# A change to a kernel

A Trainium2 kernel in raw Bass. Each change is traced through the code before it is run; then its result is given, and at the end why.

## The inputs

From the reference program:

~~~python
D_MODEL = 1024
BATCH = 1
SEQ = 1024
DEPTH = 1
DEC_BATCH = 8
DEC_SEQ = 4
PAST_LEN = 1024
PAGE_SIZE = 128
D_MIX = D_MODEL
MLA_HEADS = 8
QK_NOPE_DIM = 64
QK_ROPE_DIM = 32
QK_HEAD_DIM = QK_NOPE_DIM + QK_ROPE_DIM
V_HEAD_DIM = 64
Q_LORA_RANK = 256
KV_LORA_RANK = 128
MLA_WIDTH = MLA_HEADS * V_HEAD_DIM
RET_HEADS = 8
RET_DK = 64
RET_DV = 64
RET_WIDTH = RET_HEADS * RET_DV
RET_CHUNK = 128
ROPE_THETA = 10000.0
QUERY_BLOCK = 128
IN_SIZES = (Q_LORA_RANK, KV_LORA_RANK, QK_ROPE_DIM, RET_HEADS * RET_DK, RET_HEADS * RET_DK, RET_HEADS * RET_DV, RET_WIDTH)
D_IN = sum(IN_SIZES)
PEER_KEYS = 128
PEER_EXPERTS = PEER_KEYS * PEER_KEYS
PEER_HEADS = 8
PEER_QDIM = 256
PEER_TOPK = 16
PEER_BLOCK = 256
EPS = 1e-6
kernel_name = "hymba_mla_retnet_peer_step"
_drawn_inputs = setup_inputs
def setup_inputs(seed: int = 0) -> dict:
    key = jax.random.key(seed)
    ks = jax.random.split(key, 24)
    n_pages = PAST_LEN // PAGE_SIZE
    n_used = DEC_BATCH * n_pages
    n_pool = n_used + n_used // 4
    def nrm(k, shape, scale):
        return jax.random.normal(k, shape, jnp.float32) * scale
    def gain(k, shape):
        return 1.0 + 0.02 * jax.random.normal(k, shape, jnp.float32)
    page_table = jax.random.permutation(ks[0], n_pool)[:n_used].reshape(DEC_BATCH, n_pages).astype(jnp.int32)
    return {
        'x_prompt': nrm(ks[1], (BATCH, SEQ, D_MODEL), 1.0),
        'x_sample': nrm(ks[2], (DEC_BATCH, DEC_SEQ, D_MODEL), 1.0),
        'cache_kv_latent': nrm(ks[3], (DEPTH, n_pool, PAGE_SIZE, KV_LORA_RANK), 1.0),
        'cache_k_rope': nrm(ks[4], (DEPTH, n_pool, PAGE_SIZE, QK_ROPE_DIM), 1.0),
        'state_ret': nrm(ks[5], (DEPTH, DEC_BATCH, RET_HEADS, RET_DK, RET_DV), 0.5),
        'page_table': page_table,
        'attn_norm_w': gain(ks[6], (DEPTH, D_MODEL)),
        'w_in': nrm(ks[7], (DEPTH, D_MODEL, D_IN), D_MODEL ** -0.5),
        'q_a_norm_w': gain(ks[8], (DEPTH, Q_LORA_RANK)),
        'w_uq': nrm(ks[9], (DEPTH, Q_LORA_RANK, MLA_HEADS * QK_HEAD_DIM), Q_LORA_RANK ** -0.5),
        'q_norm_w': gain(ks[10], (DEPTH, QK_HEAD_DIM)),
        'kv_a_norm_w': gain(ks[11], (DEPTH, KV_LORA_RANK)),
        'w_ukv': nrm(ks[12], (DEPTH, KV_LORA_RANK, MLA_HEADS * (QK_NOPE_DIM + V_HEAD_DIM)), KV_LORA_RANK ** -0.5),
        'k_norm_w': gain(ks[13], (DEPTH, QK_HEAD_DIM)),
        'ret_norm_w': gain(ks[14], (DEPTH, RET_WIDTH)),
        'w_o': nrm(ks[15], (DEPTH, D_MIX, D_MODEL), D_MIX ** -0.5),
        'ffn_norm_w': gain(ks[16], (DEPTH, D_MODEL)),
        'w_peer_q': nrm(ks[17], (DEPTH, D_MODEL, PEER_HEADS * PEER_QDIM), D_MODEL ** -0.5),
        'peer_sub_keys1': nrm(ks[18], (DEPTH, PEER_KEYS, PEER_QDIM // 2), (PEER_QDIM // 2) ** -0.5),
        'peer_sub_keys2': nrm(ks[19], (DEPTH, PEER_KEYS, PEER_QDIM // 2), (PEER_QDIM // 2) ** -0.5),
        'peer_u': nrm(ks[20], (DEPTH, PEER_EXPERTS, D_MODEL), D_MODEL ** -0.5),
        'peer_v': nrm(ks[21], (DEPTH, PEER_EXPERTS, D_MODEL), 0.3),
    }
def setup_inputs(seed=0):
    import zlib
    import numpy as np
    out = dict(_drawn_inputs(seed))
    spreads = {}
    factors = {'q_a_norm_w': 8.0,
     'q_norm_w': 7.205,
     'k_norm_w': 8.0,
     'ret_norm_w': 3.692,
     'ffn_norm_w': 2.708}
    for name, (base, spread) in spreads.items():
        noise = np.random.default_rng([zlib.crc32(name.encode()), seed]).standard_normal(out[name].shape)
        drawn = base * np.exp(spread * noise) if base else spread * noise
        out[name] = __import__('jax').numpy.asarray(drawn.astype(out[name].dtype))
    for name, factor in factors.items():
        out[name] = (out[name] * factor).astype(out[name].dtype)
    return out
~~~

## The kernel

This version passes the check below. Parts that the changes do not touch are left out, as marked.

~~~python
from contextlib import ExitStack
import concourse.bass as bass
from concourse import mybir
ALU = mybir.AluOpType
ACT = mybir.ActivationFunctionType
F32 = mybir.dt.float32
I32 = mybir.dt.int32
U32 = mybir.dt.uint32
AX_X = mybir.AxisListType.X
P = 128
D = 1024
DC = D // P
TILES = 8
ST = 32
SEQS, STEPS = 8, 4
PAGES = 8
H = 8
NOPE, ROPE = 64, 32
QK = NOPE + ROPE
QR, KVR = 256, 128
LAT = QR + KVR + ROPE
K = 16
SLOTS = H * K
GROUPS, GS = 4, 32
U_RING, V_RING = 8, 9
PIECE = 256
N_IN, N_LAT, N_O, N_PQ = 10, 2, 4, 8
O_0 = N_IN + N_LAT
PQ_0 = O_0 + N_O
PIECES = PQ_0 + N_PQ
S_TILE = 1
B_TILES = (2, 3)
EPS = 1e-6
SCALE = QK ** -0.5
LOWEST = -3.0e38
class Steps:
    def __init__(self, eng, sem):
        self.eng, self.sem, self.n, self.last = eng, sem, 0, None
    def done(self, instruction):
        instruction.then_inc(self.sem, 1)
        self.n += 1
        self.last = (self.sem, self.n)
    def raises(self, instruction, sem, value):
        instruction.then_inc(sem, 1)
        self.last = (sem, value)
    def wait(self, behind=0):
        if self.last is None:
            return
        sem, value = self.last
        if behind:
            assert sem is self.sem
            if value > behind:
                self.eng.wait_ge(sem, value - behind)
        else:
            self.eng.wait_ge(sem, value)
    def close(self):
        self.wait()
# ... lines 58 to 61 left out
def piece_order():
    order = []
# ... lines 64 to 85 stand in the diff
                        attn_w, weights, qa_w, q_w, kva_w, w_ukT, k_w, ret_w,
                        ffn_w, keys1T, keys2T, up_rows, down_rows,
# ... lines 88 to 92 left out
    with ExitStack() as ctx:
        mix_rows = nc.dram_tensor("mix_rows", (ST, D), F32).ap()
        def sb(name, shape, dt=F32):
            return ctx.enter_context(nc.sbuf_tensor(name, shape, dt))
        def sem(name):
            return ctx.enter_context(nc.semaphore(name))
        ps = ctx.enter_context(nc.psum_tensor("ps", [P, 8, 512], F32))
        acc = ps[:, 0:2, :]
        def bank(i, n=P, w=512):
            return ps[0:n, 2 + i, 0:w]
        ident = sb("ident", [P, P])
        attn_wc = sb("attn_wc", [P, DC])
# ... lines 105 to 116 left out
        resid = sb("resid", [P, D])
        rope_t = sb("rope_t", [P, 192])
        table = sb("table", [P, D])
        wbuf = sb("wbuf", [P, 2, DC, PIECE])
        xT = sb("xT", [P, DC, P])
        mix = sb("mix", [P, D])
        ss = sb("ss", [P, 4])
        lat = sb("lat", [P, LAT])
# ... lines 125 to 129 left out
        rq = qT[:, 0:4, :].rearrange("p h q -> p (h q)")
        rk = qT[:, 4:8, :].rearrange("p h q -> p (h q)")
        rv = sb("rv", [P, 512])
        th = sb("th", [P, 512])
        R = sb("R", [P, 4, 64])
        root_x = sb("root_x", [P, 16])
# ... lines 136 to 153 left out
        junk = arena[:, 3072:4096]
# ... lines 155 to 198 left out
        spare_k = kT[:, :, 512:1024]
        spare_v = vN[:, 4:8, :].rearrange("p t c -> p (t c)")
        def of_s(t, one, other):
            return one if t == TILES else other
        QT = spare_v[:, 0:256].rearrange("p (b h s) -> p b h s", b=SEQS, h=H)
        QPC = spare_v[:, 256:512]
# ... lines 205 to 214 left out
        x_s = spare_v[0:ST, 1024:2048]
        Rs = spare_k[:, 0:4, :].rearrange("p r (b v) -> p r b v", b=SEQS)
        wkT = spare_k[:, 4, :].rearrange("p (r l) -> p r l", r=4)
        rope_s = spare_k[:, 5, 0:192]
        cross_s = spare_k[:, 5, 192:256].rearrange("p (h b) -> p h b", h=H)
        same_s = spare_k[:, 5, 256:264]
        dec_state_s = spare_k[:, 5, 264:268]
# ... lines 222 to 227 stand in the diff
        osq_s = x_s[:, 512:1024]
        qflat = qT[:, :, :].rearrange("p h q -> p (h q)")
# ... lines 230 to 235 left out
        kpT = rv[:, :].rearrange("p (b c) -> p b c", b=2)
        kp, kpt = th[:, 0:256], th[:, 256:512]
        rpages = xT[:, 0:4].rearrange("p c q -> p (c q)").rearrange("p (j c) -> p j c", j=PAGES)
        cnew = xT[0:STEPS, 4:8]
        QPT = h_cur[:, :].rearrange("p (q b h s) -> p q b h s", q=4, b=SEQS, h=H)
# ... lines 241 to 257 left out
        piece_done = sem("piece_done")
        vec = sem("vector_steps")
        act_s = sem("scalar_steps")
        squares = sem("squares")
        wide_ready = sem("wide_ready")
        turned = sem("turned")
        xT_a = sem("xT_a")
        xT_b = sem("xT_b")
# ... lines 266 to 269 left out
        th_ready = sem("th_ready")
        rg_ready = sem("rg_ready")
        rotated = sem("rotated")
# ... lines 273 to 318 left out
        y_stored = sem("y_stored")
        R_stored = sem("R_stored")
# ... lines 321 to 326 stand in the diff
        s_pages_in = sem("s_pages_in")
        raw_taken = sem("raw_taken")
# ... lines 329 to 367 left out
        PROJECT = [3, 3, 3, 3, 3, 5]
        QKV = [3, 2, 3, 3, 2, 2]
# ... lines 370 to 376 stand in the diff
        PEER = [[2, 2], [2, 2], [2, 1], [2, 2], [2, 2], [1, 2], [2, 2], [1, 2], [2, 2]]
        TURN_OVER = 4
        def sites():
            bounds = []
            for t in range(TILES + 1):
                at = (t - 1) * SLOTS + sum(sum(two) for two in PEER[TURN_OVER:])
                if t < TILES:
                    sizes = FRONTS[t]
# ... lines 385 to 387 left out
                for n in sizes + before + after:
                    at += n
                    bounds.append(max(at, 0))
            assert at == SLOTS * TILES + GS, at
# ... lines 392 to 407 left out
        def _(sp):
            def load_tile(t):
                if t:
                    sp.wait_ge(h_moved, t)
                    sp.wait_ge(wide_ready, wide_no(t - 1, 2))
                if t == TILES:
                    sp.dma_start(resid[0:ST], x_sample).then_inc(tile_in, 16)
                    sp.wait_ge(s_mix_out, 16 * 2)
                    sp.dma_start(mix[0:ST], mix_rows).then_inc(s_mix_in, 16)
                    return
                sp.dma_start(resid[:], x_prompt[t * P:(t + 1) * P, :]).then_inc(tile_in, 16)
                sp.dma_start(rope_t[:], rope_rows[t * P:(t + 1) * P, :]).then_inc(tile_in, 16)
                sp.dma_start(table[:], decay_in).then_inc(tile_in, 16)
            def load_piece(t, w):
                at = PIECE_AT[t, w]
                if at >= 2:
                    sp.wait_ge(piece_done, at - 1)
                n = {N_IN: 2 * 768, N_IN + 1: 2 * 512}.get(w, DC * PIECE)
                sp.dma_start(piece_of(t, w)[:, 0:n], weights[w][:, 0:n]).then_inc(w_in_buf[at % 2], 16)
            def store_latents(t, latent, pe, n):
                sp.wait_ge(lat_ready, in_order(t) + 1)
                sp.dma_start(latent, latn[0:n, QR:QR + KVR]).then_inc(lat_stored, 16)
                sp.dma_start(pe, lat[0:n, QR + KVR:LAT]).then_inc(lat_stored, 16)
            def load_mask(t):
                sp.wait_ge(inner_ready, in_order(t) + 1)
                sp.dma_start(table[:, 0:(t + 1) * P], mask_rows[:, (TILES - 1 - t) * P:TILES * P]).then_inc(mask_in, 16)
# ... lines 434 to 448 stand in the diff
                load_piece(t, O_0)
                if t == B_TILES[0]:
                    load_piece(t, O_0 + 1)
# ... lines 452 to 454 left out
                if t != B_TILES[0]:
                    load_piece(t, O_0 + 1)
                if t == S_TILE:
# ... lines 458 to 462 left out
                    sp.wait_ge(s_mla_taken, 1)
                    sp.dma_start(mix_rows[:, 0:512], mla_s).then_inc(s_mix_out, 16)
# ... lines 465 to 470 stand in the diff
                        load_pages(B_TILES.index(t + 1), w - PQ_0 - 2)
            def store_y(t):
# ... lines 473 to 480 left out
            def page_no(b, j):
                return sp.value_load(ptab[0:1, b * PAGES + j:b * PAGES + j + 1], min_val=0, max_val=cache_latent.shape[0] - 1)
# ... lines 483 to 501 left out
            def load_sample(i):
                if i == 0:
                    for dst, src in ((x_s, x_sample), (rope_s[0:ST], rope_rows[TILES * P:TILES * P + ST, :]), (wkT, w_ukT),
                                     (cross_s[0:ST], s_decay_cross), (same_s[0:ST], s_same),
                                     (dec_state_s, s_decay_state), (dec_k_s[0:ST], s_decay_k),
                                     (dec_in_s[0:ST], s_decay_in), (mask4, mask_new)):
                        sp.dma_start(dst, src).then_inc(s_const_in, 16)
                else:
                    for b in range(SEQS):
                        sp.dma_start(Rs[:, i - 1, b, :], state[b, 2 * i - 2:2 * i].rearrange("h k v -> (h k) v")).then_inc(s_state_in, 16)
            def load_pages_tables(i):
                sp.wait_ge(scores_ready, H * B_TILES[i] + 5)
                sp.dma_start(rpages, rope_pages).then_inc(s_pages_in, 16)
                sp.wait_ge(lat_stored, 32 * (S_TILE + 2))
# ... lines 516 to 518 left out
            def store_states():
# ... lines 520 to 524 left out
                sp.dma_start(mix_rows[:, 512:1024], th[0:ST]).then_inc(s_mix_out, 16)
            load_tile(0)
            for dst, src in ((ident, eye), (attn_wc, attn_w)):
                sp.dma_start(dst[:], src).then_inc(first_in, 16)
            for w in range(2):
                load_piece(0, w)
            for dst, src in ((kva_wb, kva_w.partition_broadcast(P)), (qa_wc, qa_w),
# ... lines 532 to 535 left out
                sp.dma_start(dst[:], src).then_inc(const_in, 16)
# ... lines 537 to 551 left out
        def _(pool):
# ... lines 553 to 564 left out
            def v_rows(t, g, j):
# ... lines 566 to 568 left out
                at = g * GS + (j if t == TILES else (j % 4) * 8 + j // 4)
# ... lines 570 to 586 left out
        def _(pe):
# ... lines 588 to 595 left out
            def v_round(t, g, r):
# ... lines 597 to 601 left out
                for half in range(2):
                    for c in range(4):
                        v = t * SLOTS + g * GS + 4 * r + c
                        at = (4 * r + c if t == TILES else 8 * c + r) * GS
                        if half == 0:
                            pe.wait_ge(v_in[v % V_RING], 16 * (v // V_RING + 1))
                        mm = pe.matmul(acc[32 * c:32 * c + 32, half, :], (Zs if t == TILES else Z)[:, at:at + GS],
                                       v_ring[:, v % V_RING, half * 512:(half + 1) * 512], start=False, stop=last)
# ... lines 610 to 617 stand in the diff
                    mm = pe.transpose(ps[:, 2 + c // 4, (c % 4) * P:(c % 4) * P + n],
                                      src[0:n, c * P:(c + 1) * P], ident[0:n, 0:n])
                mm.then_inc(turned, 1)
# ... lines 621 to 641 stand in the diff
                        slots()
                    if w == 5:
                        latents(t, n)
            def project(t, w, n):
                cols = LAT - PIECE if w == 1 else PIECE
# ... lines 647 to 652 stand in the diff
            def weights_landed(t, w):
# ... lines 654 to 659 stand in the diff
                for g, b in ((0, 2), (1, 1)):
                    for c in range(2):
                        mm = pe.matmul(bank(b, n, 384), latT[:, c, 0:n], uq[:, c, g * 384:(g + 1) * 384],
                                       start=(c == 0), stop=(c == 1))
                mm.then_inc(piece_done, 1)
            def heads_turn(t):
                pe.wait_ge(qk_ready, t + 1)
                pe.wait_ge(inner_ready, in_order(t) + 1)
                pe.wait_ge(R_ready, t + 2)
                for h in range(H):
                    mm = pe.transpose(ps[0:QK, 2 + (0, 5)[h // 4], (h % 4) * P:(h % 4 + 1) * P], qbuf[:, h, :], ident[:])
                mm.then_inc(qT_ps, 1)
                for h in range(H):
                    mm = pe.transpose(ps[0:QK, 2 + (3, 4)[h // 4], (h % 4) * P:(h % 4 + 1) * P], kbuf[:, h, :], ident[:])
# ... lines 674 to 679 left out
            def retention_inner(t, n):
                pe.wait_ge(rT_ready, in_order(t) + 1)
# ... lines 682 to 687 left out
            def retention_out(t, n):
                pe.wait_ge(inner_ready, in_order(t) + 1)
# ... lines 690 to 693 left out
            def qkv_and_retention(t, slots):
                queries(t, P)
                weights_landed(t, N_IN + 1)
                pe.wait_ge(rotated, in_order(t) + 1)
# ... lines 698 to 700 left out
                mm.then_inc(kv_ps if t in B_TILES else piece_done, 1)
                slots()
                pe.wait_ge(rg_ready, in_order(t) + 1)
# ... lines 704 to 725 left out
            def attention(t, s):
                if s < H:
                    if s == 0:
                        pe.wait_ge(o_taken, in_order(t) + 1)
# ... lines 730 to 767 left out
            def peer(t, s, n, slots):
# ... lines 769 to 771 left out
                for j in range(2):
                    if s < H:
# ... lines 774 to 778 left out
                        if j == 1:
                            mm.then_inc(piece_done, 1)
# ... lines 781 to 825 left out
            def page_scores(b, frees_piece):
# ... lines 827 to 831 left out
                for j in range(PAGES + 1):
# ... lines 833 to 837 left out
                    if frees_piece and j == 0:
                        mm.then_inc(piece_done, 1)
                    mm = pe.matmul(ps[0:n, 5, j * 32:(j + 1) * 32], k, qr.rearrange("p h s -> p (h s)"), start=False, stop=True)
                mm.then_inc(sT_ps, 1)
            def batch_softmax(i, slots):
# ... lines 843 to 846 left out
                pe.transpose(ps[:, 5, 304:304 + STEPS], sT[0:STEPS, PAGES].rearrange("p b c -> p (b c)"),
                             ident[0:STEPS, 0:STEPS]).then_inc(s_ps, 1)
# ... lines 849 to 852 left out
                pe.transpose(ps[0:STEPS, 5, 0:P], prob[:, 1024:1028], ident[:]).then_inc(s_pT_ps, 1)
# ... lines 854 to 866 left out
                pe.transpose(ps[:, 5, 2 * P:3 * P], ol[:, :], ident[:]).then_inc(s_oT_ps, 1)
            def sample_batch(i, slots):
# ... lines 869 to 871 left out
                pe.wait_ge(wide_ready, wide_no(t, 1))
# ... lines 873 to 883 left out
                if i == 1:
# ... lines 885 to 887 left out
                    mm.then_inc(piece_done, 1)
                    pe.wait_ge(s_mla_taken, 1)
# ... lines 890 to 896 stand in the diff
                pe.wait_ge(s_q_ready, 1)
                for r in range(4):
                    pe.transpose(ps[:, 2, r * 32:(r + 1) * 32], mix_s[0:n, r * P:(r + 1) * P], ident[0:n, 0:n])
                for h in range(H):
                    pe.transpose(ps[:, 3, h * 32:(h + 1) * 32], qp4[0:n, h * P:(h + 1) * P], ident[0:n, 0:n])
                pe.transpose(ps[0:64, 4, 0:32], kp2n[0:n, :], ident[0:n, 0:n]).then_inc(s_q_ps, 1)
# ... lines 903 to 927 left out
                for h in range(H):
# ... lines 929 to 932 left out
                    if h == 0:
                        pe.wait_ge(inner_ready, in_order(t) + 1)
# ... lines 935 to 938 left out
                pe.wait_ge(o_taken, in_order(t) + 1)
# ... lines 940 to 966 left out
        def _(act):
            own = Steps(act, act_s)
            def gelu(t, g):
                act.wait_ge(dot_done, t * SLOTS + (g + 1) * GS)
                at = slice(g * GS, (g + 1) * GS)
                act.activation(gelus[:, at], dots[:, at], ACT.Gelu).then_inc(gelu_done, 1)
# ... lines 973 to 987 left out
            def put_y(t):
# ... lines 989 to 991 left out
                own.wait()
# ... lines 993 to 1001 left out
            def turned_copy(t, j, n, scale):
                act.wait_ge(turned, turn_no(t, j))
                own.wait()
                if scale is None:
                    src = bank(1).rearrange("p (c q) -> p c q", c=4)[:, :, 0:n]
                    own.raises(act.activation(xT[:, 4:8, 0:n], src, ACT.Copy), xT_b, turn_no(t, j))
                else:
                    for c in range(4):
                        ins = act.activation(xT[:, 4 + c, 0:n], bank(1, P, c * P + n)[:, c * P:], ACT.Copy, scale=scale[:, 4 + c:5 + c])
                        if c < 3:
                            own.done(ins)
                    own.raises(ins, xT_b, turn_no(t, j))
            def square_sum(src, n, width, at, wide=junk):
                own.wait()
                out = wide if width == D else junk_lat
                return act.activation(out[0:n, 0:width], src, ACT.Square, accum_out=ss[0:n, at:at + 1])
            def norm_in(t, n):
                if t == TILES:
                    act.wait_ge(s_const_in, 16 * 9)
                else:
# ... lines 1022 to 1045 stand in the diff
                own.done(act.activation(sqq[0:n, 0:384], bank(2, n, 384), ACT.Square))
                return act.activation(sqq[0:n, 384:768], bank(1, n, 384), ACT.Square)
            def qkv(t):
                own.done(q_squares(t, P))
                if t in B_TILES:
                    act.wait_ge(kv_ps, B_TILES.index(t) + 1)
                else:
                    act.wait_ge(piece_done, PIECE_AT[t, N_IN + 1] + 1)
                own.raises(act.activation(sqk, bank(3), ACT.Square), squares, square_no(t, 3))
                for g, b in ((0, 2), (1, 1)):
                    own.done(act.activation(qbuf[:, 4 * g:4 * g + 4], bank(b, P, 384).rearrange("p (h d) -> p h d", h=4), ACT.Copy))
                own.raises(act.activation(kbuf[:, :, 0:NOPE], bank(3).rearrange("p (h d) -> p h d", h=H), ACT.Copy), raw_ready, t + 1)
                own.raises(act.activation(vN[:, t, :], bank(4), ACT.Copy), v_ready, t + 1)
# ... lines 1059 to 1064 left out
            def retention(t, n, banks):
                act.wait_ge(rT_ps, in_order(t) + 1)
                own.wait()
                rqT_, rkT_ = of_s(t, (rqT_s, rkT_s), (rqT, rkT))
                if t == TILES:
                    act.wait_ge(acc_set, S_TILE)
# ... lines 1071 to 1073 left out
            def attention(t, s):
                if s < H:
                    act.wait_ge(scores_ready, H * t + s + 1)
                    w = (t + 1) * P
                    own.raises(act.activation(scores[:, s % 2, 0:w], scores[:, s % 2, 0:w], ACT.Exp, bias=nb[:, s:s + 1],
                                              scale=SCALE, accum_out=sums[:, s:s + 1]), prob_ready, H * t + s + 1)
# ... lines 1080 to 1091 left out
            def h_squares(t, n):
# ... lines 1093 to 1096 left out
                own.wait()
                own.raises(act.activation(h_cur[0:n], resid[0:n], ACT.Copy), h_moved, t + 1)
            def peer(t, s, n):
                if s < H:
                    act.wait_ge(piece_done, PIECE_AT[t, PQ_0 + s] + 1)
# ... lines 1102 to 1104 left out
                    dst = pq[:, s % 2, :].rearrange("p (j q) -> p j q", j=2)[:, :, 0:n]
                    own.raises(act.activation(dst, src, ACT.Copy), pq_ready, H * t + s + 1)
            def copy_keys(t, s, n):
                if s >= 1:
# ... lines 1109 to 1112 left out
                    own.raises(act.activation(sS[0:n, h % 2], ps[0:n, 6 + h % 2, 0:256].rearrange("p (j k) -> p j k", j=2), ACT.Copy),
                               keys_copied, H * t + h + 1)
            def gate_exps(t, n):
                act.wait_ge(gate_in, t + 1)
                own.raises(act.activation(gate_x[0:n], gate_x[0:n], ACT.Exp), gate_exp, t + 1)
            def out_and_peer(t, n, slots, following):
# ... lines 1119 to 1125 left out
                turned_copy(t, 2, n, None)
                slots()
# ... lines 1128 to 1133 stand in the diff
                    slots()
            def project(t, n, slots):
                turned_copy(t, 0, n, attn_wc)
                slots()
# ... lines 1138 to 1143 stand in the diff
                        slots()
                values_and_gates(t, n)
            def prompt_front(t, slots):
                project(t, P, slots)
# ... lines 1148 to 1150 left out
                retention(t, P, (5, 0))
                slots()
# ... lines 1153 to 1160 stand in the diff
                    slots()
                if t == S_TILE:
# ... lines 1163 to 1168 left out
            def pages_turned(b):
# ... lines 1170 to 1172 left out
                own.wait()
# ... lines 1174 to 1187 left out
            def scores_copied(b):
                act.wait_ge(sT_ps, b + 1)
                c = b % BATCH
                own.wait()
                own.done(act.activation(sT[:, 0:PAGES, c, :], ps[:, 5, 0:256].rearrange("p (j c) -> p j c", j=PAGES), ACT.Copy))
                own.raises(act.activation(sT[0:STEPS, PAGES, c, :], ps[0:STEPS, 5, 256:288], ACT.Copy), sT_copied, b + 1)
            def batch_softmax(i, slots):
                slots()
                act.wait_ge(s_max, i + 1)
                own.wait()
# ... lines 1198 to 1206 left out
            def sample_batch(i, slots):
# ... lines 1208 to 1217 left out
                    scores_copied(b)
                batch_softmax(i, slots)
# ... lines 1220 to 1226 stand in the diff
                slots()
                retention(t, n, (3, 4))
# ... lines 1229 to 1232 left out
            def sample_rest(slots):
# ... lines 1234 to 1237 left out
                own.wait()
                own.done(act.activation(xn[:, 0, 0:512], bank(0), ACT.Copy))
                own.raises(act.activation(xn[:, 0, 512:1024], bank(1), ACT.Copy), xn_spread, 1)
# ... lines 1241 to 1252 left out
        def _(dve):
            own = Steps(dve, vec)
            def do(instruction_of, *args, behind=0, **kwargs):
                own.wait(behind)
                own.done(instruction_of(*args, **kwargs))
            def do_signal(sem_, value, instruction_of, *args, behind=0, **kwargs):
                own.wait(behind)
                own.raises(instruction_of(*args, **kwargs), sem_, value)
# ... lines 1261 to 1268 left out
            def make_coefs(t, g):
                at = slice(g * GS, (g + 1) * GS)
# ... lines 1271 to 1288 left out
            def hand_numbers(t, g):
                if t >= 2 and g == 0:
                    dve.wait_ge(v_done, SLOTS * (t - 1))
                at = slice(g * GS, (g + 1) * GS)
                do_signal(handed, group_no(t, g) + 1, dve.transpose, codesT[:, t % 2, at], codes[:, t % 2, at])
            def hand_sample():
                t = TILES
                do_signal(sample_f, 1, dve.tensor_copy, mix[0:ST, 0:P], codes[0:ST, 0])
# ... lines 1297 to 1303 left out
            def turned_copy(t, j, n, scale):
                dve.wait_ge(turned, turn_no(t, j))
                src, dst = bank(0).rearrange("p (c q) -> p c q", c=4)[:, :, 0:n], xT[:, 0:4, 0:n]
                if scale is None:
                    do_signal(xT_a, turn_no(t, j), dve.tensor_copy, dst, src)
                else:
# ... lines 1310 to 1316 stand in the diff
                else:
                    do_signal(wide_ready, wide_no(t, 0), dve.tensor_scalar, mix[0:n], resid[0:n], root_y[0:n, 0:1], None, ALU.mult)
            def rotate(dst, src, cos, sin, tmp, shape, signal=None):
                half = shape[-1] // 2
                do(dve.tensor_tensor, tmp, src, cos, ALU.mult)
                do(dve.tensor_tensor, dst[:, :, 0:half], src[:, :, half:], sin[:, :, 0:half], ALU.mult, behind=1)
                do(dve.tensor_tensor, dst[:, :, half:], src[:, :, 0:half], sin[:, :, half:], ALU.mult, behind=2)
                if signal:
                    do_signal(*signal, dve.tensor_tensor, dst, dst, tmp, ALU.add)
                else:
                    do(dve.tensor_tensor, dst, dst, tmp, ALU.add)
            def heads(ap, d=64):
                return ap.rearrange("p (h d) -> p h d", d=d)
# ... lines 1330 to 1338 stand in the diff
                do(dve.tensor_scalar, root_x[0:n, 0:1], ss[0:n, 1:2], 1.0 / QR, EPS, ALU.mult, ALU.add)
                do(dve.tensor_scalar, root_x[0:n, 1:2], ss[0:n, 2:3], 1.0 / KVR, EPS, ALU.mult, ALU.add)
                root(n, 2)
                if t:
                    dve.wait_ge(lat_stored, 32 * in_order(t))
                do(dve.tensor_scalar, latn[0:n, 0:QR], lat[0:n, 0:QR], root_y[0:n, 0:1], None, ALU.mult)
                do_signal(lat_ready, in_order(t) + 1, dve.scalar_tensor_tensor, out=latn[0:n, QR:], in0=lat[0:n, QR:QR + KVR],
                          scalar=root_y[0:n, 1:2], in1=kva_wb[0:n], op0=ALU.mult, op1=ALU.mult)
            def latents_turned(t, n):
                dve.wait_ge(latT_ps, in_order(t) + 1)
                src = ps[:, 3, 0:384].rearrange("p (c q) -> p c q", c=3)
                do(dve.tensor_tensor, latT[:, 0:2, 0:n], src[:, 0:2, 0:n], over(qa_wc[:], 2, [P, 2, n]), ALU.mult)
                do_signal(latT_ready, in_order(t) + 1, dve.tensor_copy, of_s(t, latTn, latT[:, 2])[:, 0:n], src[:, 2, 0:n])
            def norm_queries(n, from_psum):
                rows = rope_s if from_psum else rope_t
# ... lines 1354 to 1362 left out
            def rotated_key(dst, n):
                rows = rope_s if n == ST else rope_t
# ... lines 1365 to 1367 left out
            def qkv(t, slots):
                do_signal(kd_ready, t + 1, dve.tensor_tensor, heads(kd), heads(rk[:]), over(dec_k[:], 2, [P, H, 64]), ALU.mult)
                slots()
                dve.wait_ge(squares, square_no(t, 3))
# ... lines 1372 to 1408 left out
            def retention_decay(t):
                dve.wait_ge(inner_ps, in_order(t) + 1)
# ... lines 1411 to 1419 left out
            def retention_sum(t):
                dve.wait_ge(o_ps, in_order(t) + 1)
                do_signal(o_taken, in_order(t) + 1, dve.tensor_tensor, oret, bank(1), oret, ALU.add)
            def attention(t, s):
                if s == 0:
                    dve.wait_ge(mask_in, 16 * (t + 1))
                if s < H:
                    dve.wait_ge(scores_ps, H * t + s + 1)
                    own.wait()
# ... lines 1429 to 1445 left out
            def out(t, n, slots):
                if t == TILES:
                    dve.wait_ge(tile_in, 48 * TILES + 16)
                dve.wait_ge(piece_done, PIECE_AT[t, O_0 + 1] + 1)
                do(dve.tensor_tensor, resid[0:n, 0:512], resid[0:n, 0:512], bank(2, n), ALU.add)
                slots()
                dve.wait_ge(piece_done, PIECE_AT[t, O_0 + 3] + 1)
                do_signal(h_ready, t + 1, dve.tensor_tensor, resid[0:n, 512:], resid[0:n, 512:], bank(3, n), ALU.add)
            def norm_ffn(t, n):
                dve.wait_ge(squares, square_no(t, 4))
# ... lines 1456 to 1491 left out
            def gate_logits(t, n):
# ... lines 1493 to 1497 left out
                do(dve.tensor_tensor, gates[0:n, t % 2].rearrange("p (h k) -> p h k", h=H), gate_x[0:n],
                   over(ms8[0:n, 0:8], 2, [n, H, K]), ALU.mult)
            HEADS_HERE = 6
            def out_and_peer(t, n, slots, following):
# ... lines 1502 to 1510 left out
                here = HEADS_HERE if following else H
# ... lines 1512 to 1517 stand in the diff
                        slots()
# ... lines 1519 to 1527 stand in the diff
                    do(dve.tensor_scalar, ret_wb[:], ret_wb[:], 0.5, None, ALU.mult)
                slots()
                latents(t, n)
                slots()
                head_before(6)
                slots()
                head_before(7)
                slots()
                latents_turned(t, n)
                slots()
                if 0 < t < TILES:
                    gate_logits(t - 1, P)
# ... lines 1540 to 1547 stand in the diff
                qkv(t, slots)
# ... lines 1549 to 1556 left out
                slots()
                for s in range(H + 2):
# ... lines 1559 to 1566 stand in the diff
                if t in B_TILES:
                    sample_batch(B_TILES.index(t), slots)
# ... lines 1569 to 1571 left out
            def sample_queries(slots):
                t, n = TILES, ST
                do(dve.tensor_tensor, heads(kd[0:n]), heads(rk[0:n]), over(dec_k_s[0:n], 2, [n, H, 64]), ALU.mult)
                dve.wait_ge(squares, square_no(t, 3))
                do(dve.tensor_reduce, ms8[0:n, 0:8], heads(sqq[0:n], QK), AX_X, ALU.add)
                do(dve.tensor_scalar, root_x[0:n, 0:8], ms8[0:n, 0:8], 1.0 / QK, EPS, ALU.mult, ALU.add)
                root(n, 8)
                norm_queries(n, True)
                do(dve.tensor_tensor, heads(mix_s[0:n, 0:512]), qbuf[0:n, :, 0:NOPE], over(k_wb[0:n, 0:NOPE], 1, [n, H, NOPE]), ALU.mult)
# ... lines 1581 to 1585 left out
                dve.wait_ge(acc_set, S_TILE)
# ... lines 1587 to 1593 left out
                for a in range(2):
                    src = bank(2 + a, P, 128).rearrange("p (r b s) -> p b r s", r=4, b=SEQS)
                    dst = QT.rearrange("p b (r a) s -> p a b r s", a=2)[:, a]
# ... lines 1597 to 1600 left out
            def sample_retention(slots):
                t, n = TILES, ST
                dve.wait_ge(inner_ps, in_order(t) + 1)
                for g, b in ((0, 0), (1, 5)):
                    src = heads(bank(b, n), P)[:, :, 0:n]
                    dmat = half(dec_in_s[0:n].rearrange("p (h i) -> p h i", h=H), g)
                    own.wait()
# ... lines 1608 to 1634 left out
                dve.wait_ge(o_ps, in_order(t) + 1)
# ... lines 1636 to 1697 left out
            def sample_batch(i, slots):
# ... lines 1699 to 1704 left out
                for q in range(4):
                    of = slice(32 * q, 32 * q + 32)
                    dst, src = QPT[of, q], QPC[of].rearrange("p (b h s) -> p b h s", b=SEQS, h=H)
# ... lines 1708 to 1722 left out
                if i == 1:
                    dve.wait_ge(piece_done, PIECE_AT[t, N_IN + 1] + 1)
                    do_signal(s_mla_taken, 1, dve.tensor_copy, mla_s, bank(0, ST))
                slots()
# ... lines 1727 to 1733 stand in the diff
                slots()
            def sample_rest(slots):
# ... lines 1736 to 1741 left out
            norm_in(0, P)
# ... lines 1743 to 1835 left out
        args.append(nc.dram_tensor(name, a.shape, mybir.dt.from_np(a.dtype), kind="ExternalInput").ap())
    for name, shape in outs.items():
        args.append(nc.dram_tensor(name, shape, F32, kind="ExternalOutput").ap())
# ... lines 1839 to 1844 left out
~~~

## The check

Each version is built for the chip and then run in the instruction-level simulator with its race detector on. The run must end, and the outputs must be finite and agree with the reference within bounds. A version can fail by a data race, a semaphore race, a deadlock, NaN or inf, wrong values, a read of memory that it has not written, or a refusal by the build. The simulator fills memory that was never written with NaN and refuses most reads of bytes that still belong to an earlier tile.

## Change 1, to the kernel above

~~~diff
--- before.py
+++ after.py
@@ -64,22 +64,20 @@
     for t in range(TILES):
         order += [(t, w) for w in range(O_0)]
         if t == S_TILE:
-            order += [(TILES, w) for w in range(O_0 - 1)]
+            order += [(TILES, N_IN)]
         order += [(t, w) for w in range(O_0, PIECES)]
     return order + [(TILES, w) for w in range(O_0, PIECES)]
 PIECE_AT = {tw: i for i, tw in enumerate(piece_order())}
 def in_order(t):
     return S_TILE + 1 if t == TILES else t + (t > S_TILE)
 def turn_no(t, j):
-    if t == TILES:
-        return 3 * S_TILE + 2 if j == 0 else 3 * TILES + j + 1
-    return 3 * t + j + 1 + ((t, j) > (S_TILE, 0))
+    return 3 * t + j + 1 - (t == TILES)
 def wide_no(t, j):
     return 3 * t + j + 1 - 2 * (t == TILES)
 def square_no(t, j):
     if t == TILES:
-        return 4 * S_TILE + 3 + j if j < 4 else 4 * TILES + 4
-    return 4 * t + j + 3 * ((t, j) > (S_TILE, 3))
+        return 4 * TILES + 4 if j == 4 else 4 * S_TILE + (2 if j == 1 else 3 + j)
+    return 4 * t + j + ((t, j) > (S_TILE, 1)) + 2 * ((t, j) > (S_TILE, 3))
 def over(ap, axis, shape):
     return ap.unsqueeze(axis).to_broadcast(shape)
 def hybrid_decoder_step(nc, x_prompt, x_sample, cache_latent, cache_rope, state, page_table,
@@ -222,6 +220,11 @@
         dec_k_s = spare_k[:, 5, 268:276]
         dec_in_s = spare_k[:, 6, 0:256]
         xn_s = xn[:, S_TILE % 2]
+        xT_s = spare_k[:, 7, 0:256].rearrange("p (c t) -> p c t", c=DC)
+        q_lat_s, kv_lat_s = spare_k[0:ST, 6, 256:512], spare_k[0:ST, 7, 256:256 + LAT - QR]
+        rq_s, rk_s = x_s[:, 0:512], x_s[:, 512:1024]
+        rv_s, rg_s = xn_s[0:ST, 0:512], xn_s[0:ST, 512:1024]
+        S_BANK = (0, 1, 0, 2, 2)
         qp4 = xn[:, S_TILE % 2]
         mix_s = xT[:, :, :].rearrange("p c q -> p (c q)")
         crossv_s = x_s[:, 0:512]
@@ -321,6 +324,9 @@
         kv_ps = sem("kv_ps")
         s_const_in = sem("s_const_in")
         s_x_ready = sem("s_x_ready")
+        s_turned = sem("s_turned")
+        s_xT = sem("s_xT")
+        s_proj_taken = sem("s_proj_taken")
         s_mla_taken = sem("s_mla_taken")
         s_mix_out = sem("s_mix_out")
         s_mix_in = sem("s_mix_in")
@@ -370,7 +376,7 @@
         ATTEND = [4] * H + [5, 5]
         OUT = [4, 4, 4, 2, 2, 2]
         FRONTS = {t: PROJECT + QKV + ATTEND + OUT for t in range(TILES)}
-        FRONTS[1] = [3, 2, 3, 2, 3, 3] + [2] * 6 + [1] * H + [2, 2] + [3, 3, 4, 3, 4, 4, 4, 4, 4, 3, 3, 2, 3] + [2, 2, 2, 2, 1, 2]
+        FRONTS[1] = [3, 3, 3, 3, 4, 7] + [2] * 6 + [1] * H + [2, 2] + [4, 3, 4, 3, 4, 4, 4, 4, 3, 4] + [2, 2, 2, 2, 1, 2]
         FRONTS[2] = [3, 2, 3, 2, 3, 3] + [2] * 6 + [1, 2, 1, 1, 2, 1, 1, 1, 1, 1] + [3] + [3, 3, 2] * BATCH + [3, 2, 2, 2] + [2, 2, 2, 2, 1, 2]
         FRONTS[3] = [3, 2, 3, 2, 3, 3] + [2] * 6 + [1, 2, 1, 2, 1, 2, 1, 1, 2, 1] + [2] + [3, 3, 2] * BATCH + [3, 2, 2, 1] + [2, 2, 2, 2, 1, 2]
         LAST = [9, 9, 5, 3, 3, 3] + [3, 3] * H + [2, 2] + [58]
@@ -434,15 +440,14 @@
             def front(t):
                 for w in range(0 if t else 2, O_0):
                     load_piece(t, w)
-                    if t == S_TILE and 2 <= w < 7:
-                        load_sample(w - 2)
+                    if t == S_TILE and 2 <= w < 6:
+                        load_sample(w - 1)
                 if t >= 2:
                     store_y(t - 2)
                 store_latents(t, lat_prompt[t * P:(t + 1) * P, :], pe_prompt[t * P:(t + 1) * P, :], P)
                 load_mask(t)
                 if t == S_TILE:
-                    for w in range(O_0 - 1):
-                        load_piece(TILES, w)
+                    load_piece(TILES, N_IN)
                     store_latents(TILES, lat_sample, pe_sample, ST)
                 if t in B_TILES:
                     load_pages_tables(B_TILES.index(t))
@@ -465,6 +470,8 @@
                 for w in range(O_0 + 2, PQ_0 + 2):
                     load_piece(t, w)
                 load_tile(t + 1)
+                if t + 1 == S_TILE:
+                    load_sample(0)
                 for w in range(PQ_0 + 2, PIECES):
                     load_piece(t, w)
                     if t + 1 in B_TILES:
@@ -610,8 +617,8 @@
                         if half == 1:
                             mm.then_inc(v_done, 1)
             def turn(t, j, src, n):
-                if t == TILES and j < 2:
-                    pe.wait_ge(*((s_x_ready, 1), (s_mix_in, 16))[j])
+                if t == TILES and j == 1:
+                    pe.wait_ge(s_mix_in, 16)
                 else:
                     pe.wait_ge(wide_ready, wide_no(t, j))
                 for c in range(DC):
@@ -621,21 +628,43 @@
             def xT_copied(t, j):
                 pe.wait_ge(xT_a, turn_no(t, j))
                 pe.wait_ge(xT_b, turn_no(t, j))
+            def turn_sample():
+                pe.wait_ge(s_x_ready, 1)
+                for c in range(DC):
+                    mm = pe.transpose(ps[:, 5, c * ST:(c + 1) * ST], xn_s[0:ST, c * P:(c + 1) * P], ident[0:ST, 0:ST])
+                mm.then_inc(s_turned, 1)
+            def sample_piece(w):
+                if w == 0:
+                    pe.wait_ge(s_xT, 1)
+                elif w in (4, 6, 8):
+                    pe.wait_ge(s_proj_taken, w // 2 - 1 + w // 8)
+                cols = LAT - PIECE if w == 1 else PIECE
+                for c in range(DC):
+                    mm = pe.matmul(ps[0:ST, 2 + S_BANK[w // 2], (w % 2) * PIECE:(w % 2) * PIECE + cols], xT_s[:, c], wbuf[:, PIECE_AT[S_TILE, w] % 2, c, 0:cols],
+                                   start=(c == 0), stop=(c == DC - 1))
+                mm.then_inc(piece_done, 1)
             def piece(t, w, out, n, cols=PIECE):
                 if w in (0, O_0):
                     xT_copied(t, 0 if w == 0 else 1)
                 weights_landed(t, w)
                 for c in range(DC):
                     mm = pe.matmul(out, xT[:, c, 0:n], wbuf[:, PIECE_AT[t, w] % 2, c, 0:cols], start=(c == 0), stop=(c == DC - 1))
-                mm.then_inc(piece_done, 1)
+                if t == S_TILE and w < N_IN:
+                    sample_piece(w)
+                else:
+                    mm.then_inc(piece_done, 1)
             IN_BANK = (2, 2, 3, 3, 4, 4, 5, 5, 0, 0)
             def project_all(t, n, slots):
-                turn(t, 0, of_s(t, xn_s, mix), n)
+                turn(t, 0, mix, n)
+                if t == S_TILE:
+                    turn_sample()
                 slots()
                 for w in range(N_IN):
-                    if t == TILES and w == 4:
-                        pe.wait_ge(wide_ready, wide_no(S_TILE, 1))
-                    if 0 < t < TILES and w == 4:
+                    if t == S_TILE and w == 2:
+                        pe.wait_ge(s_xT, 1)
+                    if t == S_TILE and w == 8:
+                        pe.wait_ge(s_proj_taken, 3)
+                    if t and w == 4:
                         pe.wait_ge(keys_copied, H * t)
                     project(t, w, n)
                     if w % 2 == 1:
@@ -647,6 +676,8 @@
                 piece(t, w, ps[0:n, 2 + IN_BANK[w], (w % 2) * PIECE:(w % 2) * PIECE + cols], n, cols)
             def latents(t, n):
                 pe.wait_ge(lat_ready, in_order(t) + 1)
+                if t == S_TILE:
+                    pe.wait_ge(s_proj_taken, 2)
                 for c in range(3):
                     mm = pe.transpose(ps[:, 3, c * P:c * P + n], latn[0:n, c * P:(c + 1) * P], ident[0:n, 0:n])
                 mm.then_inc(latT_ps, 1)
@@ -654,6 +685,8 @@
                 at = PIECE_AT[t, w]
                 pe.wait_ge(w_in_buf[at % 2], 16 * (at // 2 + 1))
             def queries(t, n):
+                if t == S_TILE:
+                    pe.wait_ge(s_proj_taken, 5)
                 pe.wait_ge(latT_ready, in_order(t) + 1)
                 weights_landed(t, N_IN)
                 uq = uq_of(t)
@@ -890,7 +923,10 @@
                 slots()
             def sample_mixer(slots):
                 t, n = TILES, ST
-                project_all(t, n, slots)
+                pe.wait_ge(wide_ready, wide_no(S_TILE, 1))
+                latents(t, n)
+                for _ in range(3):
+                    slots()
                 queries(t, n)
                 slots()
                 pe.wait_ge(rg_ready, in_order(t) + 1)
@@ -1022,24 +1058,40 @@
                     act.wait_ge(tile_in, 48 * (t + 1))
                     if t >= 3:
                         act.wait_ge(y_stored, 16 * (t - 2))
-                own.raises(square_sum(of_s(t, x_s, resid)[0:n, :], n, D, 0, of_s(t, xn_s, junk)), squares, square_no(t, 1))
+                own.raises(square_sum(of_s(t, x_s, resid)[0:n, :], n, D, of_s(t, 1, 0), of_s(t, xn_s, junk)), squares, square_no(t, 1))
             def lat_squares(t, n):
-                act.wait_ge(piece_done, PIECE_AT[t, 1] + 1)
+                if t < TILES:
+                    act.wait_ge(piece_done, PIECE_AT[t, 1] + 1)
                 if t:
                     act.wait_ge(lat_stored, 32 * in_order(t))
                 own.wait()
-                own.done(act.activation(lat[0:n, :], bank(2, n, LAT), ACT.Copy))
+                if t < TILES:
+                    own.done(act.activation(lat[0:n, :], bank(2, n, LAT), ACT.Copy))
+                else:
+                    own.done(act.activation(lat[0:n, 0:QR], q_lat_s, ACT.Copy))
+                    own.done(act.activation(lat[0:n, QR:LAT], kv_lat_s, ACT.Copy))
                 own.done(square_sum(lat[0:n, 0:QR], n, QR, 1))
                 own.done(square_sum(lat[0:n, QR:QR + KVR], n, KVR, 2))
                 own.raises(square_sum(lat[0:n, QR + KVR:LAT], n, ROPE, 3), squares, square_no(t, 2))
             def values_and_gates(t, n):
-                act.wait_ge(piece_done, PIECE_AT[t, 7] + 1)
+                if t < TILES:
+                    act.wait_ge(piece_done, PIECE_AT[t, 7] + 1)
                 own.wait()
-                own.done(act.activation(rv[0:n, :], bank(5, n), ACT.Copy))
-                act.wait_ge(piece_done, PIECE_AT[t, 9] + 1)
+                own.done(act.activation(rv[0:n, :], of_s(t, rv_s, bank(5, n)), ACT.Copy))
+                if t < TILES:
+                    act.wait_ge(piece_done, PIECE_AT[t, 9] + 1)
                 if t == S_TILE + 1:
                     act.wait_ge(s_mix_out, 16)
-                own.raises(act.activation(th[0:n, :], bank(0, n), ACT.Tanh, scale=0.5), th_ready, in_order(t) + 1)
+                own.raises(act.activation(th[0:n, :], of_s(t, rg_s, bank(0, n)), ACT.Tanh, scale=0.5), th_ready, in_order(t) + 1)
+            def take_sample_pieces(i):
+                act.wait_ge(piece_done, PIECE_AT[S_TILE, 2 * i + 1] + 1)
+                own.wait()
+                src = bank(S_BANK[i], ST)
+                if i == 0:
+                    own.done(act.activation(q_lat_s, src[:, 0:QR], ACT.Copy))
+                    own.raises(act.activation(kv_lat_s, src[:, QR:LAT], ACT.Copy), s_proj_taken, 1)
+                else:
+                    own.raises(act.activation((rq_s, rk_s, rv_s, rg_s)[i - 1], src, ACT.Copy), s_proj_taken, i + 1)
             def q_squares(t, n):
                 act.wait_ge(piece_done, PIECE_AT[t, N_IN] + 1)
                 own.wait()
@@ -1128,6 +1180,8 @@
                 for s in range(H + 1):
                     if s == 4 and following:
                         norm_in(t + 1, following)
+                        if t + 1 == S_TILE:
+                            norm_in(TILES, ST)
                     copy_keys(t, s, n)
                     slots()
                     peer(t, s, n)
@@ -1138,6 +1192,8 @@
                 for w in range(N_IN):
                     if w == 1:
                         lat_squares(t, n)
+                    if t == S_TILE and w % 2 == 1:
+                        take_sample_pieces(w // 2)
                     if w == N_IN - 1 and 0 < t < TILES:
                         gate_exps(t - 1, P)
                     if w % 2 == 1:
@@ -1153,8 +1209,6 @@
                 slots()
                 slots()
                 heads_turned(t)
-                if t == S_TILE:
-                    norm_in(TILES, ST)
                 slots()
                 for s in range(H + 2):
                     attention(t, s)
@@ -1220,7 +1274,10 @@
                 slots()
             def sample_mixer(slots):
                 t, n = TILES, ST
-                project(t, n, slots)
+                lat_squares(t, n)
+                values_and_gates(t, n)
+                for _ in range(3):
+                    slots()
                 own.raises(q_squares(t, n), squares, square_no(t, 3))
                 slots()
                 slots()
@@ -1310,7 +1367,8 @@
                     do_signal(xT_a, turn_no(t, j), dve.tensor_tensor, dst, src, over(scale[:, 0:4], 2, [P, 4, n]), ALU.mult)
             def norm_in(t, n):
                 dve.wait_ge(squares, square_no(t, 1))
-                do(dve.tensor_scalar, root_x[0:n, 0:1], ss[0:n, 0:1], 1.0 / D, EPS, ALU.mult, ALU.add)
+                at = of_s(t, 1, 0)
+                do(dve.tensor_scalar, root_x[0:n, 0:1], ss[0:n, at:at + 1], 1.0 / D, EPS, ALU.mult, ALU.add)
                 root(n, 1)
                 if t == TILES:
                     do_signal(s_x_ready, 1, dve.tensor_scalar, xn_s[0:n], x_s[0:n], root_y[0:n, 0:1], None, ALU.mult)
@@ -1330,9 +1388,10 @@
             def half(ap, a):
                 return ap.rearrange("p (r a) d -> p a r d", a=2)[:, a]
             def rotate_retention(t, n, w, b, dst, signal=None):
-                dve.wait_ge(piece_done, PIECE_AT[t, w - 1] + 1)
+                if t < TILES:
+                    dve.wait_ge(piece_done, PIECE_AT[t, w - 1] + 1)
                 rows = of_s(t, rope_s, rope_t)
-                rotate(heads(dst[0:n]), heads(bank(b, n)), over(rows[0:n, 64:128], 1, [n, H, 64]),
+                rotate(heads(dst[0:n]), heads(of_s(t, (rq_s, rk_s)[b - 3], bank(b, n))), over(rows[0:n, 64:128], 1, [n, H, 64]),
                        over(rows[0:n, 128:192], 1, [n, H, 64]), heads(ropet[0:n]), [n, H, 64], signal)
             def latents(t, n):
                 dve.wait_ge(squares, square_no(t, 2))
@@ -1512,6 +1571,8 @@
                 for s in range(H + 1):
                     if s == HEADS_HERE and following:
                         norm_in(t + 1, following)
+                        if t + 1 == S_TILE:
+                            norm_in(TILES, ST)
                     if 1 <= s <= here:
                         peer(t, s - 1, n, slots)
                     else:
@@ -1519,9 +1580,13 @@
                     slots()
             def project(t, n, slots):
                 def head_before(h):
-                    if 0 < t < TILES:
+                    if t:
                         peer(t - 1, h, P, lambda: None)
                 turned_copy(t, 0, n, attn_wc)
+                if t == S_TILE:
+                    dve.wait_ge(s_turned, 1)
+                    do_signal(s_xT, 1, dve.tensor_tensor, xT_s, ps[:, 5, 0:DC * ST].rearrange("p (c t) -> p c t", c=DC),
+                              over(attn_wc[:], 2, [P, DC, ST]), ALU.mult)
                 if t == 0:
                     dve.wait_ge(const_in, 16 * N_CONST)
                     dve.wait_ge(const_set, 2)
@@ -1540,8 +1605,10 @@
                 slots()
                 rotate_retention(t, n, 4, 3, rq)
                 rotate_retention(t, n, 6, 4, rk, (rotated, in_order(t) + 1))
+                gate(t, n)
+            def gate(t, n):
                 dve.wait_ge(th_ready, in_order(t) + 1)
-                do_signal(rg_ready, in_order(t) + 1, dve.scalar_tensor_tensor, out=th[0:n], in0=th[0:n], scalar=1.0, in1=bank(0, n),
+                do_signal(rg_ready, in_order(t) + 1, dve.scalar_tensor_tensor, out=th[0:n], in0=th[0:n], scalar=1.0, in1=of_s(t, rg_s, bank(0, n)),
                           op0=ALU.add, op1=ALU.mult)
             def prompt_front(t, slots):
                 project(t, P, slots)
@@ -1559,8 +1626,6 @@
                     attention(t, s)
                     if 1 <= s <= 4:
                         (group_mean, group_spread, group_root, group_gate)[s - 1](oret)
-                    if s == 6 and t == S_TILE:
-                        norm_in(TILES, ST)
                     slots()
                 if t == S_TILE:
                     sample_mixer(slots)
@@ -1727,7 +1792,14 @@
             def sample_mixer(slots):
                 t, n = TILES, ST
                 do(dve.memset, ones32[:], 1.0)
-                project(t, n, slots)
+                latents(t, n)
+                slots()
+                rotate_retention(t, n, 4, 3, rq)
+                slots()
+                latents_turned(t, n)
+                rotate_retention(t, n, 6, 4, rk, (rotated, in_order(t) + 1))
+                gate(t, n)
+                slots()
                 sample_queries(slots)
                 slots()
                 sample_retention(slots)
~~~

### Trace

1. Hunks, in order.
 - piece_order: the sample's input pieces leave and only (TILES, N_IN) stays. turn_no and square_no are renumbered.
 - New views: xT_s, q_lat_s, kv_lat_s in spare_k; rq_s, rk_s in x_s; rv_s, rg_s in xn_s; S_BANK. New semaphores: s_turned, s_xT, s_proj_taken.
 - FRONTS[1] is rewritten.
 - SP: load_sample(0) moves to the end of tile 0, and one sample piece load remains.
 - PE: turn_sample, sample_piece, and extra waits in project_all, latents and queries; sample_mixer is shortened.
 - ACT: sample norm moves earlier with ss column 1; lat_squares and values_and_gates read the saved copies; take_sample_pieces is new.
 - DVE: norm_in(TILES) moves earlier, xT_s is written, gate is split out, sample_mixer is shortened.

2. Piece numbers. PIECES = 24, so (1,w) is 24+w for w 0..11, (8,10) is 36 and (1,12) is 37. Formerly 11 pieces were inserted, now 1; both are odd, so later buffer parities hold. The load of 36 waits for piece_done 35, which frees piece 34's buffer. For t = 1 and w < 10 the increment moves into sample_piece, one per piece, after both groups of matmuls have read wbuf. queries(8) raises the count to 37, and q_squares waits for 37. The guards `if t < TILES` keep every printed PIECE_AT[TILES, w<10] from being looked up.

3. Counters. turned: tiles 0..7 give 24, then (8,1) = 24+2-1 = 25 and (8,2) = 26; turn_sample raises s_turned instead. squares: (0,4) = 4, (1,1) = 5, (8,1) = 6, (1,2) = 7, (1,3) = 8, (8,2) = 9, (8,3) = 10, (1,4) = 11, (2,1) = 12, (7,4) = 35, (8,4) = 36. ACT issues norm_in(1), norm_in(8), lat, q, sample lat, sample q in just that order.

4. Slot sites. The sample part of FRONTS[1] goes from 13 to 10 entries; each engine's project made six slots() calls and now makes three. The sums are 23+12+8+4+37+11 = 95 and formerly 16+12+8+4+44+11 = 95. Starting at 18, the bounds in project are 21, 24, 27, 30, 34, 41. Does crossing 32 at site five, before gate_logits, block? PROJECT gives 33 at site five for other tiles under the same order of calls, so this crossing is already served.

5. Early sample norm. SP issues load_sample(0) after load_tile(1), and ACT waits `s_const_in, 16 * 9`. ACT squares into xn_s and puts the sum in ss column 1, because column 0 still holds tile 1's sum until DVE's s == 6. DVE waits squares 6, reads column 1, writes xn_s and raises s_x_ready. Can lat_squares(1) overwrite column 1 too soon? It waits for piece_done of (1,1); sample_piece(0) before that waits s_xT, which DVE raises after norm_in(8). Closed.

6. PSUM banks, by ps index. Prompt pieces use 4,4,5,5,6,6,7,7,2,2; sample pieces 2,2,3,3,2,2,4,4,4,4; turn_sample uses 5.
 - Sample pieces 0..3 in 2 and 3 follow xT_copied, so both turned copies have been read.
 - Prompt piece 2 in 5 waits s_xT 1, so DVE has read the turned sample.
 - Sample piece 4 in 2 waits s_proj_taken 1, after take 0.
 - Piece 6 in 4 waits 2. ACT ran lat_squares(1), which empties ps 4, before take 1, so 2 covers it.
 - Prompt piece 8 in 2 waits 3; sample piece 8 in 4 waits 3+1 = 4.
 - latents(1) in 3 waits 2; queries(1) in 3 and 4 waits 5.
 Could tile 0's PEER query copies still read ps 5 at turn_sample? PE needs pq_ready of the last head for its key scores before that point, though the exact wait is in left-out lines.

7. Deadlock around those waits. ACT runs take 0 at w=1, take 1 at 3, and so on, each needing only pieces up to 2i+1. PE asks at w=6 for take 1, at prompt 8 for take 2, at sample 8 for take 3. No wait looks ahead. PE's latents(1) at w=5 waits lat_ready, from DVE after squares 7, which ACT raised at w=1. DVE waits s_turned before its first slots(), and PE raises it before its own. Closed.

8. Saved copies. rq_s and rk_s overwrite x_s after s_xT, hence after DVE read it. rv_s and rg_s overwrite xn_s after PE's transposes, ordered by piece_done. q_lat_s is [32,256] and kv_lat_s [32,160], matching bank columns 0:256 and 256:416. dec_in_s ends at 256 of row 6; whether left-out lines put mask4 or latTn in row 7 cannot be seen.

9. Removed piece_done waits in the sample mixer.
 - rv[0:32] written by ACT: tile 1's retention reads precede attention on PE, and ACT has waited scores_ready, which follows scores_ps. The Trainium skill's tensor page says matmuls complete in program order.
 - th[0:32]: group_gate runs at s=4 on DVE; ACT has waited scores_ready of s=5..7.
 - rq, rk alias qT: DVE has waited scores_ps of head 7, the last score read.
 - lat: ACT waits lat_stored 64, and DVE's key rotation precedes scores_ready.
 - PE latents(8) into ps 3: waits wide_ready 5 and lat_ready 3, the latter behind ACT's squares 9, after attention on both engines.
 - mix_s over xT: DVE waits squares 10, behind piece_done 37.

10. qp4 shares xn_s with rv_s and rg_s. DVE's own gate reads rg_s earlier, and th_ready follows ACT's rv copy and tanh, ScalarE being strict FIFO by the Trainium skill's TensorE page. SP's store_latents(8) waits lat_ready 3 before loading O_0; the mixer needs no O piece, so no cycle forms.

11. Operands: the transposes use ident[0:32,0:32], xT_s is a full [128,8,32] SBUF output from one PSUM input, and sample matmuls have K=128, M=32 within one bank. All are legal.

12. No fault was met. The riskiest new access is sample piece 6 into ps 4 behind tile 1's latents; `pe.wait_ge(s_proj_taken, w // 2 - 1 + w // 8)` closes it. The rest of the doubt lies in left-out aliases of the spare regions. The forecast is a pass.

Verdict before the run: it passes the check (chance of passing: 81 in 100).

### Result

The version passed the check. It also gave the right result on a Trainium2 chip.

## Why change 1 passed

A near version failed with a data race:

~~~text
PsumBankConflict: PSUM bank conflict (core 0): Activation READ(ps) and the earlier PE WRITE(ps) both use PSUM bank 2, partitions 0-31, and nothing orders them: the earlier instruction is PE instruction #411 and engine Activation is only synchronized with PE instructions through #401.
Prior Instruction I-11480 :  PE Matmult out=[dt.float32@ps_set+1280:[[4096, 32], [1, 160]]] in=[dt.float32@wbuf_set+2304:[[4096, 128], [1, 160]], dt.float32@kT_set+7712:[[8192, 128], [1, 32]]] start_tensor_calc=False stop_tensor_calc=False tile_size=(128, 32) tile_position=(0, 0) 
[cut]
~~~

From that version to this one (the hunks that bear on the fault; 4 others are left out):

~~~diff
--- before.py
+++ after.py
@@ -225,7 +225,5 @@
         rq_s, rk_s = x_s[:, 0:512], x_s[:, 512:1024]
         rv_s, rg_s = xn_s[0:ST, 0:512], xn_s[0:ST, 512:1024]
-        S_PIECES = [q_lat_s, kv_lat_s] + [a[:, i * PIECE:(i + 1) * PIECE] for a in (rq_s, rk_s, rv_s, rg_s) for i in range(2)]
-        def s_piece_bank(w):
-            return ps[0:ST, 2 + (0 if w < 8 else 2), (w % 2) * PIECE:(w % 2) * PIECE + S_PIECES[w].shape[1]]
+        S_BANK = (0, 1, 0, 2, 2)
         qp4 = xn[:, S_TILE % 2]
         mix_s = xT[:, :, :].rearrange("p c q -> p (c q)")
@@ -639,9 +637,9 @@
                 if w == 0:
                     pe.wait_ge(s_xT, 1)
-                if w >= 2:
-                    pe.wait_ge(s_proj_taken, w - 1)
-                cols = S_PIECES[w].shape[1]
+                elif w in (4, 6, 8):
+                    pe.wait_ge(s_proj_taken, w // 2 - 1 + w // 8)
+                cols = LAT - PIECE if w == 1 else PIECE
                 for c in range(DC):
-                    mm = pe.matmul(s_piece_bank(w), xT_s[:, c], wbuf[:, PIECE_AT[S_TILE, w] % 2, c, 0:cols],
+                    mm = pe.matmul(ps[0:ST, 2 + S_BANK[w // 2], (w % 2) * PIECE:(w % 2) * PIECE + cols], xT_s[:, c], wbuf[:, PIECE_AT[S_TILE, w] % 2, c, 0:cols],
                                    start=(c == 0), stop=(c == DC - 1))
                 mm.then_inc(piece_done, 1)
@@ -1084,8 +1084,13 @@
                     act.wait_ge(s_mix_out, 16)
                 own.raises(act.activation(th[0:n, :], of_s(t, rg_s, bank(0, n)), ACT.Tanh, scale=0.5), th_ready, in_order(t) + 1)
-            def take_sample_piece(w):
-                act.wait_ge(piece_done, PIECE_AT[S_TILE, w] + 1)
+            def take_sample_pieces(i):
+                act.wait_ge(piece_done, PIECE_AT[S_TILE, 2 * i + 1] + 1)
                 own.wait()
-                own.raises(act.activation(S_PIECES[w], s_piece_bank(w), ACT.Copy), s_proj_taken, w + 1)
+                src = bank(S_BANK[i], ST)
+                if i == 0:
+                    own.done(act.activation(q_lat_s, src[:, 0:QR], ACT.Copy))
+                    own.raises(act.activation(kv_lat_s, src[:, QR:LAT], ACT.Copy), s_proj_taken, 1)
+                else:
+                    own.raises(act.activation((rq_s, rk_s, rv_s, rg_s)[i - 1], src, ACT.Copy), s_proj_taken, i + 1)
             def q_squares(t, n):
                 act.wait_ge(piece_done, PIECE_AT[t, N_IN] + 1)
@@ -1186,8 +1191,8 @@
                 slots()
                 for w in range(N_IN):
-                    if t == S_TILE:
-                        take_sample_piece(w)
                     if w == 1:
                         lat_squares(t, n)
+                    if t == S_TILE and w % 2 == 1:
+                        take_sample_pieces(w // 2)
                     if w == N_IN - 1 and 0 < t < TILES:
                         gate_exps(t - 1, P)
~~~

The easiest place to break was PSUM bank 2, partitions 0-31, where `S_BANK` puts two sample pieces side by side: piece 0 in columns 0:256 and piece 1 in 256:416. ScalarE must not read one half while TensorE writes the other. `act.wait_ge(piece_done, PIECE_AT[S_TILE, 2 * i + 1] + 1)` makes ACT wait for the odd piece, so both halves are finished. For i = 0 the count is 26. The next writer of that bank, piece 4, waits `s_proj_taken` 1.

The near version took each piece separately, on `PIECE_AT[S_TILE, w] + 1`, while its PE waited only `if w >= 2`. Its message names a write at `ps_set+1280` of 160 columns: bank 2, column 256, so piece 1, with `xT_s` chunk 1 and weight buffer 1. The ACT read is unnamed; it is likely `take_sample_piece(0)`. PE #401 to #411 fits the eight matmuls of prompt piece 1 plus two of sample piece 1.

The deciding rule comes from the message and from the Trainium skill's PSUM page: engines may not use one bank and quadrant at once, even at disjoint columns. The near version on a chip: not run.

The trace in hindsight. The forecast was right. Step 6 decided it, with step 7's "each needing only pieces up to 2i+1". Neither step says that this odd index keeps ACT's read off the neighbouring half-bank write, which is what the near version lacked; step 12 instead named piece 6 into ps 4 as riskiest, a wait that does hold.

One false step: step 4, "PROJECT gives 33 at site five for other tiles". Tiles 2 and 3 have their own FRONTS, 3+2+3+2+3 = 13, so 18+13 = 31 there; 33 holds for tiles 4 to 7.

Step 6 on the tile 0 query copies and step 8 on row 7 rested on left-out lines. The pass settles both doubts for the simulator, and the chip run gave the right result.

To carry over. When a change puts two matmul outputs in halves of one PSUM bank and quadrant, check that the reading engine waits for both halves, or that the second half's write waits for the read of the first, and that the next write to that bank waits for the read; disjoint columns give no protection.
